# A change to a kernel

A Trainium2 kernel in Tile. Each change is traced through the code before it is run; then its result is given, and at the end why.

## The inputs

From the reference program:

~~~python
D_MODEL = 2048
BATCH = 1
SEQ = 256
DEPTH = 2
MEM_LEN = 256
N_HEADS = 12
MIX_WIDTH = 3 * D_MODEL // 4
HEAD_DIM = MIX_WIDTH // N_HEADS
DIFF_QK_DIM = HEAD_DIM // 2
N_KV_HEADS = 4
GQA_GROUP = N_HEADS // N_KV_HEADS
KV_WIDTH = N_KV_HEADS * HEAD_DIM
WINDOW = 128
BLOCK = 128
N_MEM_HEADS = 4
MEM_WIDTH = D_MODEL - MIX_WIDTH
MEM_HEAD_DIM = MEM_WIDTH // N_MEM_HEADS
D_FF = 4 * D_MODEL
N_BUCKETS = 32
MAX_DISTANCE = 128
RMS_EPS = 1e-6
NEG_INF = -1e30
N_LAYERS_A = (DEPTH + 1) // 2
N_LAYERS_B = DEPTH // 2
IN_A = 3 * MIX_WIDTH + MEM_WIDTH
IN_B = MIX_WIDTH + 2 * KV_WIDTH + MEM_WIDTH
kernel_name = "hybrid_diffattn_swa_sink_memxattn_encoder"
_drawn_inputs = setup_inputs
def setup_inputs(seed: int = 0) -> dict:
    key = jax.random.key(seed)
    ks = jax.random.split(key, 26)
    f32 = jnp.float32
    def w(k, shape, fan_in):
        return jax.random.normal(k, shape, f32) * fan_in ** -0.5
    def gain(k, shape):
        return 1.0 + 0.05 * jax.random.normal(k, shape, f32)
    x = jax.random.normal(ks[0], (BATCH, SEQ, D_MODEL), f32)
    mem = jax.random.normal(ks[1], (BATCH, MEM_LEN, D_MODEL), f32)
    offset = jax.random.randint(ks[2], (BATCH, 1), 0, 1024, dtype=jnp.int32)
    positions = offset + jnp.arange(SEQ, dtype=jnp.int32)[None, :]
    return {
        "x": x,
        "mem": mem,
        "positions": positions,
        "rel_bias": 0.5 * jax.random.normal(ks[3], (N_BUCKETS, N_HEADS), f32),
        "norm_attn": gain(ks[4], (DEPTH, D_MODEL)),
        "norm_mem": gain(ks[5], (DEPTH, D_MODEL)),
        "norm_mlp": gain(ks[6], (DEPTH, D_MODEL)),
        "w_in_a": w(ks[7], (N_LAYERS_A, D_MODEL, IN_A), D_MODEL),
        "a_q_norm": gain(ks[8], (N_LAYERS_A, DIFF_QK_DIM)),
        "a_k_norm": gain(ks[9], (N_LAYERS_A, DIFF_QK_DIM)),
        "a_lambda_q1": 0.1 * jax.random.normal(ks[10], (N_LAYERS_A, DIFF_QK_DIM), f32),
        "a_lambda_k1": 0.1 * jax.random.normal(ks[11], (N_LAYERS_A, DIFF_QK_DIM), f32),
        "a_lambda_q2": 0.1 * jax.random.normal(ks[12], (N_LAYERS_A, DIFF_QK_DIM), f32),
        "a_lambda_k2": 0.1 * jax.random.normal(ks[13], (N_LAYERS_A, DIFF_QK_DIM), f32),
        "a_subln": gain(ks[14], (N_LAYERS_A, HEAD_DIM)),
        "w_in_b": w(ks[15], (N_LAYERS_B, D_MODEL, IN_B), D_MODEL),
        "b_q_norm": gain(ks[16], (N_LAYERS_B, HEAD_DIM)),
        "b_k_norm": gain(ks[17], (N_LAYERS_B, HEAD_DIM)),
        "b_sink": 0.5 * jax.random.normal(ks[18], (N_LAYERS_B, N_HEADS), f32),
        "w_mem_kv": w(ks[19], (DEPTH, D_MODEL, 2 * MEM_WIDTH), D_MODEL),
        "m_q_norm": gain(ks[20], (DEPTH, MEM_HEAD_DIM)),
        "m_k_norm": gain(ks[21], (DEPTH, MEM_HEAD_DIM)),
        "w_out": w(ks[22], (DEPTH, MIX_WIDTH + MEM_WIDTH, D_MODEL), MIX_WIDTH + MEM_WIDTH),
        "w_up": w(ks[23], (DEPTH, D_MODEL, D_FF), D_MODEL),
        "w_down": w(ks[24], (DEPTH, D_FF, D_MODEL), D_FF),
    }
def setup_inputs(seed=0):
    import zlib
    import numpy as np
    out = dict(_drawn_inputs(seed))
    spreads = {}
    factors = {'norm_mem': 8.0,
     'a_lambda_q1': 8.0,
     'b_q_norm': 8.0,
     'b_k_norm': 8.0,
     'b_sink': 8.0,
     'm_q_norm': 8.0,
     'm_k_norm': 8.0,
     'a_lambda_q2': 3.134}
    for name, (base, spread) in spreads.items():
        noise = np.random.default_rng([zlib.crc32(name.encode()), seed]).standard_normal(out[name].shape)
        drawn = base * np.exp(spread * noise) if base else spread * noise
        out[name] = __import__('jax').numpy.asarray(drawn.astype(out[name].dtype))
    for name, factor in factors.items():
        out[name] = (out[name] * factor).astype(out[name].dtype)
    return out
~~~

## The kernel

This version passes the check below.

~~~python
import math
from collections import deque
from contextlib import ExitStack
import numpy as np
import concourse.bacc as bacc
import concourse.bass as bass
import concourse.tile as tile
from concourse import mybir
from concourse._compat import with_exitstack
from concourse.bass_utils import run_bass_kernel_spmd
from concourse.masks import make_identity
F32 = mybir.dt.float32
F32R = mybir.dt.float32r
BF16 = mybir.dt.bfloat16
I32 = mybir.dt.int32
AF = mybir.ActivationFunctionType
ALU = mybir.AluOpType
AX = mybir.AxisListType
P = 128
S = 256
D = 2048
KT = D // P
FF = 4 * D
EPS = 1e-6
NEG = -1e30
LOWEST = -3.0e38
LAM_INIT = 0.8 - 0.6 * math.exp(-0.3 * 0)
G_ATTN, G_MEM, G_MLP = 0, 2 * KT, 4 * KT
G_AQ, G_AK, G_BQ, G_BK = 96, 97, 98, 99
G_MQ, G_MK, G_SUB = 100, 102, 104
NG = 105
R_SINK = 256
NR = 268
@with_exitstack
def trunk(ctx: ExitStack, tc: tile.TileContext, xin, memin, pos, rel, gcol, rows,
          w_a, w_b, w_mem, w_out, w_up, w_down, out):
    nc = tc.nc
    cp = ctx.enter_context(tc.tile_pool(name="cp", bufs=1))
    wp = ctx.enter_context(tc.tile_pool(name="wp", bufs=4))
    xp = ctx.enter_context(tc.tile_pool(name="xp", bufs=1))
    tp = ctx.enter_context(tc.tile_pool(name="tp", bufs=1))
    pp = ctx.enter_context(tc.tile_pool(name="pp", bufs=4, space=bass.MemoryType.PSUM))
    dp = ctx.enter_context(tc.tile_pool(name="dp", bufs=1, space=bass.MemoryType.DRAM))
    uid = [0]
    def nm(s):
        uid[0] += 1
        return f"{s}{uid[0]}"
    def bank(tag="aux"):
        return pp.tile([P, 512], F32, tag=tag, name=nm(tag))
    def half(tag):
        return xp.tile([P, 2, 256], F32R, tag=tag, name=nm(tag), bufs=16 if tag == "x2" else 12)
    def blk(shape, dt):
        return xp.tile(shape, dt, tag="blk", name=nm("blk"), bufs=10)
    def big(shape):
        return xp.tile(shape, F32, tag="big", name=nm("big"), bufs=1)
    def t2k(shape, dt=F32):
        return tp.tile(shape, dt, tag="t2k", name=nm("t2k"), bufs=6)
    def t1k():
        return tp.tile([P, 256], F32, tag="t1k", name=nm("t1k"), bufs=4)
    def small(n):
        return tp.tile([P, n], F32, tag="sm", name=nm("sm"), bufs=24)
    def as32(t):
        return t.bitcast(F32)
    gc = cp.tile([P, NG], F32, name="gc")
    nc.sync.dma_start(gc, gcol)
    xT = cp.tile([P, KT, S], F32, name="xT")
    nc.scalar.preload_act_table_set("natural_log_exp_and_others")
    ident = cp.tile([P, P], F32, name="ident")
    make_identity(nc, ident)
    ones = cp.tile([P, P], F32, name="ones")
    nc.vector.memset(ones, 1.0)
    acc = cp.tile([P, S], F32, name="acc")
    r2 = cp.tile([P, S], F32, name="r2")
    gs = cp.tile([P, 5], F32, name="gs")
    neglam = cp.tile([P, 1], F32, name="neglam")
    rw = cp.tile([P, NR], F32, name="rw")
    def inv_sqrt(dst, src, n):
        y = small(n)
        nc.scalar.activation(y, src, AF.Ln)
        nc.scalar.activation(y, y, AF.Exp, scale=-0.5)
        e = small(n)
        nc.vector.tensor_tensor(e, y, y, op=ALU.mult)
        nc.vector.scalar_tensor_tensor(e, e, -0.5, src, op0=ALU.mult, op1=ALU.mult)
        nc.vector.scalar_tensor_tensor(dst, e, 1.5, y, op0=ALU.add, op1=ALU.mult)
    pending = deque()
    def tick(n=1):
        for _ in range(n if len(pending) < 24 else 2):
            if pending:
                pending.popleft()()
    def idle():
        pass
    def flush():
        while pending:
            pending.popleft()()
    def piece(src, parts=1):
        raw = wp.tile([P, 1024], F32, tag="raw", name=nm("raw"))
        hi = wp.tile([P, 1024], F32R, tag="hi", name=nm("hi"))
        lo = wp.tile([P, 1024], F32R, tag="lo", name=nm("lo"))
        n = 1024 // parts
        for i in range(parts):
            c = slice(i * n, (i + 1) * n)
            nc.sync.dma_start(raw[:, c], src[:, c])
            nc.scalar.copy(hi[:, c], raw[:, c])
            nc.vector.tensor_tensor(lo[:, c], raw[:, c], as32(hi)[:, c], op=ALU.subtract)
        return hi, lo
    def split_gain(hi, lo, src, g):
        nc.scalar.activation(hi, src, AF.Copy, scale=g)
        nc.vector.scalar_tensor_tensor(lo, src, g, as32(hi), op0=ALU.mult, op1=ALU.subtract)
    def split(hi, lo, src):
        nc.scalar.copy(hi, src)
        nc.vector.tensor_tensor(lo, src, as32(hi), op=ALU.subtract)
    def split_tok(hi, lo, src, g):
        split_gain(hi, lo, src, g)
    def make_x2(src, g, tag="x2"):
        t = half(tag)
        split_gain(t[:, 0, :], t[:, 1, :], src, g)
        return t
    def add_sq(k, src):
        if k == 0:
            nc.scalar.activation(acc, src, AF.Square)
        else:
            sq = t1k()
            nc.scalar.activation(sq, src, AF.Square)
            nc.gpsimd.tensor_tensor(acc, acc, sq, op=ALU.add)
    def tok_stats(st):
        ps = bank()
        for t in range(2):
            nc.tensor.matmul(ps[:, t:t + 1], lhsT=acc[:, t * P:(t + 1) * P], rhs=ones[:, 0:1], start=True, stop=True)
        e1 = small(2)
        nc.vector.tensor_scalar(e1, ps[:, 0:2], 1.0 / D, EPS, op0=ALU.mult, op1=ALU.add)
        nc.vector.tensor_scalar_mul(st[:, 0:2], e1, EPS)
        inv_sqrt(st[:, 2:4], e1, 2)
    def mlp_stats():
        ps = bank()
        nc.tensor.matmul(ps[:, 0:S], lhsT=ones, rhs=acc, start=True, stop=True)
        e1 = t1k()
        nc.vector.tensor_scalar(e1, ps[:, 0:S], 1.0 / D, EPS, op0=ALU.mult, op1=ALU.add)
        nc.vector.reciprocal(r2, e1)
    def chunk_tok(w, c, X2, before=None, parts=1):
        ps = [bank("mm") for _ in range(2)]
        for j in range(8):
            if before is not None:
                before(j)
            hi, lo = piece(w[c, j], parts if j < 2 else 1)
            for t in range(2):
                for kk in range(2):
                    k = 2 * j + kk
                    ws = slice(kk * 512, kk * 512 + 512)
                    xh = X2[k][:, 0, t * P:(t + 1) * P]
                    xl = X2[k][:, 1, t * P:(t + 1) * P]
                    nc.tensor.matmul(ps[t], lhsT=xh, rhs=hi[:, ws], start=(k == 0), stop=False)
                    nc.tensor.matmul(ps[t], lhsT=xl, rhs=hi[:, ws], start=False, stop=False)
                    nc.tensor.matmul(ps[t], lhsT=xh, rhs=lo[:, ws], start=False, stop=(k == KT - 1))
            tick()
        return ps
    def chunk_out(w, c, nj, x2_of, tag, steps=1, hold=0):
        ps = [bank(tag) for _ in range(4)]
        def mms(o, k, ws, hi, lo, x2):
            flat = x2.rearrange("p a s -> p (a s)")
            if k == 0:
                nc.tensor.matmul(ps[o], lhsT=hi[:, ws], rhs=flat, start=True, stop=False)
            nc.tensor.matmul(ps[o][:, 256:512], lhsT=lo[:, ws], rhs=x2[:, 0, :], start=False, stop=False)
            if k > 0:
                nc.tensor.matmul(ps[o], lhsT=hi[:, ws], rhs=flat, start=False, stop=(k == 2 * nj - 1))
        held = []
        for j in range(nj):
            hi, lo = piece(w[c, j])
            x2 = [x2_of(2 * j), x2_of(2 * j + 1)]
            if j >= nj - hold:
                held.append((j, hi, lo, x2))
                continue
            for kk in range(2):
                for o in range(4):
                    mms(o, 2 * j + kk, slice(kk * 512 + o * P, kk * 512 + (o + 1) * P), hi, lo, x2[kk])
            tick(steps)
        for o in range(4 if held else 0):
            for j, hi, lo, x2 in held:
                for kk in range(2):
                    mms(o, 2 * j + kk, slice(kk * 512 + o * P, kk * 512 + (o + 1) * P), hi, lo, x2[kk])
        return ps
    def norm_T(ps, st, nseg, g):
        dim = 512 // nseg
        qn = []
        ms = small(2 * nseg)
        rs = small(2 * nseg)
        for t in range(2):
            sq = t2k([P, 512])
            nc.scalar.activation(sq, ps[t], AF.Square)
            m = ms[:, t * nseg:(t + 1) * nseg]
            nc.vector.tensor_reduce(m, sq.rearrange("p (n d) -> p n d", d=dim), axis=AX.X, op=ALU.add)
            nc.vector.tensor_scalar(m, m, 1.0 / dim, st[:, t:t + 1], op0=ALU.mult, op1=ALU.add)
        inv_sqrt(rs, ms, 2 * nseg)
        for t in range(2):
            q = t2k([P, 512])
            nc.vector.tensor_tensor(q.rearrange("p (n d) -> p n d", d=dim), ps[t].rearrange("p (n d) -> p n d", d=dim),
                                    rs[:, t * nseg:(t + 1) * nseg].unsqueeze(2).broadcast_to([P, nseg, dim]), op=ALU.mult)
            qn.append(q)
        hi = blk([P, 4, S], F32R)
        lo = blk([P, 4, S], F32R)
        def tr(t):
            pt = bank()
            for h in range(4):
                nc.tensor.transpose(out=pt[:, h * P:(h + 1) * P], in_=qn[t][:, h * P:(h + 1) * P], identity=ident)
            v = pt.rearrange("p (h s) -> p h s", s=P)
            split_gain(hi[:, :, t * P:(t + 1) * P], lo[:, :, t * P:(t + 1) * P], v, g)
        pending.extendleft([lambda: tr(1), lambda: tr(0), idle])
        return hi, lo
    def val_f32(ps, st):
        v = blk([P, 2, 512], F32)
        for t in range(2):
            nc.scalar.activation(v[:, t, :], ps[t], AF.Copy, scale=st[:, 2 + t:3 + t])
        return v
    def val_split(ps, st):
        hi = blk([P, 2, 512], F32R)
        lo = blk([P, 2, 512], F32R)
        for t in range(2):
            split_tok(hi[:, t, :], lo[:, t, :], ps[t], st[:, 2 + t:3 + t])
        return hi, lo
    def transpose_p(p_of):
        pt = bank()
        for kt in range(2):
            for qt in range(2):
                nc.tensor.transpose(out=pt[:, kt * S + qt * P:kt * S + (qt + 1) * P], in_=p_of(qt)[:, kt * P:(kt + 1) * P], identity=ident)
        return pt
    def diff_head(hl, qT, kT, v, bias, H2, hg):
        box = {}
        def scores():
            box["s"] = []
            m = small(4)
            nm_ = small(4)
            sm = small(4)
            ps = [bank(), bank()]
            for qt in range(2):
                qs = slice(qt * P, (qt + 1) * P)
                for a, b in ((0, 0), (0, 1), (1, 0)):
                    for c in range(2):
                        r = slice(c * 64, c * 64 + 64)
                        nc.tensor.matmul(ps[c][:, qt * S:(qt + 1) * S], lhsT=qT[a][r, hl, qs], rhs=kT[b][r, hl, :],
                                         start=(a + b == 0), stop=(a == 1))
            for qt in range(2):
                s = t2k([P, 2, S])
                for c in range(2):
                    i = c * 2 + qt
                    nc.vector.tensor_tensor_reduce(s[:, c, :], ps[c][:, qt * S:(qt + 1) * S], bias[:, hg, qt, :], 1.0, LOWEST,
                                                   ALU.add, ALU.max, m[:, i:i + 1])
                    nc.vector.tensor_scalar_mul(nm_[:, i:i + 1], m[:, i:i + 1], -1.0)
                    nc.scalar.activation(s[:, c, :], s[:, c, :], AF.Exp, bias=nm_[:, i:i + 1], scale=1.0, accum_out=sm[:, i:i + 1])
                box["s"].append(s)
            box["sm"] = sm
        def values():
            sm = box["sm"]
            rec = small(2)
            nc.vector.reciprocal(rec, sm[:, 2:4])
            rho = small(2)
            nc.vector.scalar_tensor_tensor(rho, sm[:, 0:2], neglam[:, 0:1], rec, op0=ALU.mult, op1=ALU.mult)
            for qt in range(2):
                s = box["s"][qt]
                nc.vector.scalar_tensor_tensor(s[:, 0, :], s[:, 1, :], rho[:, qt:qt + 1], s[:, 0, :], op0=ALU.mult, op1=ALU.add)
            pt = transpose_p(lambda qt: box["s"][qt][:, 0, :])
            aT = t2k([P, 512])
            nc.scalar.copy(aT, pt)
            box["aT"] = aT
        def mix():
            sm = box["sm"]
            aT = box["aT"]
            po = bank()
            ss = small(2)
            for qt in range(2):
                o = po[:, qt * P:(qt + 1) * P]
                for kt in range(2):
                    nc.tensor.matmul(o, lhsT=aT[:, kt * S + qt * P:kt * S + (qt + 1) * P], rhs=v[:, kt, hl * P:(hl + 1) * P],
                                     start=(kt == 0), stop=(kt == 1))
                junk = t1k()
                nc.scalar.activation(junk[:, 0:P], o, AF.Square, accum_out=ss[:, qt:qt + 1])
            s2 = small(2)
            nc.vector.scalar_tensor_tensor(s2, sm[:, 0:2], EPS, sm[:, 0:2], op0=ALU.mult, op1=ALU.mult)
            nc.vector.scalar_tensor_tensor(ss, ss, 1.0 / P, s2, op0=ALU.mult, op1=ALU.add)
            rs = small(2)
            inv_sqrt(rs, ss, 2)
            on = t1k()
            nc.vector.tensor_tensor(on.rearrange("p (a e) -> p a e", e=P), po[:, 0:S].rearrange("p (a e) -> p a e", e=P),
                                    rs.unsqueeze(2).broadcast_to([P, 2, P]), op=ALU.mult)
            box["on"] = on
        def finish():
            pt = bank()
            for qt in range(2):
                nc.tensor.transpose(out=pt[:, qt * P:(qt + 1) * P], in_=box["on"][:, qt * P:(qt + 1) * P], identity=ident)
            t = half("h2")
            split_gain(t[:, 0, :], t[:, 1, :], pt[:, 0:S], gs[:, 4:5])
            H2[hg] = t
        return scores, values, mix, finish
    def plain_head(hl, kl, qT, kT, v, bias, sink, H2, hg, tag):
        box = {}
        def scores():
            ps = bank()
            for qt in range(2):
                qs = slice(qt * P, (qt + 1) * P)
                o = ps[:, qt * S:(qt + 1) * S]
                nc.tensor.matmul(o, lhsT=qT[0][:, hl, qs], rhs=kT[0][:, kl, :], start=True, stop=False)
                nc.tensor.matmul(o, lhsT=qT[0][:, hl, qs], rhs=kT[1][:, kl, :], start=False, stop=False)
                nc.tensor.matmul(o, lhsT=qT[1][:, hl, qs], rhs=kT[0][:, kl, :], start=False, stop=True)
            s = t2k([P, 2, S])
            nmx = small(2)
            sm = small(2)
            if bias is not None:
                m = small(2)
                for qt in range(2):
                    nc.vector.tensor_tensor_reduce(s[:, qt, :], ps[:, qt * S:(qt + 1) * S], bias[:, hg, qt, :], 1.0, LOWEST,
                                                   ALU.add, ALU.max, m[:, qt:qt + 1])
                nc.vector.tensor_scalar(nmx, m, sink, -1.0, op0=ALU.max, op1=ALU.mult)
                src = s
            else:
                src = ps.rearrange("p (a k) -> p a k", k=S)
                nc.vector.tensor_reduce(nmx, src, axis=AX.X, op=ALU.max, negate=True)
            for qt in range(2):
                nc.scalar.activation(s[:, qt, :], src[:, qt, :], AF.Exp, bias=nmx[:, qt:qt + 1], scale=1.0, accum_out=sm[:, qt:qt + 1])
            if sink is not None:
                es = small(2)
                nc.scalar.activation(es, nmx, AF.Exp, bias=sink, scale=1.0)
                nc.vector.tensor_tensor(sm, sm, es, op=ALU.add)
            rec = small(2)
            nc.vector.reciprocal(rec, sm)
            for qt in range(2):
                nc.vector.tensor_scalar_mul(s[:, qt, :], s[:, qt, :], rec[:, qt:qt + 1])
            box["s"] = s
        def values():
            pt = transpose_p(lambda qt: box["s"][:, qt, :])
            ah = t2k([P, 512], F32R)
            al = t2k([P, 512], F32R)
            split(ah, al, pt)
            box["a"] = (ah, al)
        def finish():
            ah, al = box["a"]
            po = bank()
            o = po[:, 0:S]
            es = slice(kl * P, (kl + 1) * P)
            for kt in range(2):
                ks = slice(kt * S, (kt + 1) * S)
                nc.tensor.matmul(o, lhsT=v[0][:, kt, es], rhs=ah[:, ks], start=(kt == 0), stop=False)
                nc.tensor.matmul(o, lhsT=v[0][:, kt, es], rhs=al[:, ks], start=False, stop=False)
                nc.tensor.matmul(o, lhsT=v[1][:, kt, es], rhs=ah[:, ks], start=False, stop=(kt == 1))
            t = half(tag)
            split(t[:, 0, :], t[:, 1, :], o)
            H2[hg] = t
        return scores, values, finish
    def pipeline(heads):
        n = len(heads)
        ns = len(heads[0])
        for i in range(n + ns - 1):
            for s in range(ns):
                h = i - s
                if 0 <= h < n:
                    pending.append(heads[h][s])
    bkt = dp.tile([4, 64 * S], BF16, name="bkt")
    bsv = dp.tile([P, 12 * 2 * S], F32, name="bsv")
    tabs = {}
    def bias_buckets0():
        pq = t1k().bitcast(I32)
        nc.sync.dma_start(pq, pos.rearrange("(a s) -> a s", a=1).broadcast_to([P, S]))
        pk = small(2).bitcast(I32)
        nc.sync.dma_start(pk, pos.rearrange("(t p) -> p t", p=P))
        dl = t2k([P, 2, S], I32)
        for t in range(2):
            nc.gpsimd.tensor_tensor(dl[:, t, :], pk[:, t:t + 1].broadcast_to([P, S]), pq, op=ALU.subtract)
        f = t2k([P, 2, S])
        nc.vector.tensor_copy(f, dl)
        n = t2k([P, 2, S])
        tabs["fn"] = (f, n)
        nc.vector.scalar_tensor_tensor(n, f, -1.0, f, op0=ALU.mult, op1=ALU.max)
    def bias_buckets1():
        f, n = tabs["fn"]
        b = t2k([P, 2, S])
        tabs["b"] = b
        nc.vector.tensor_scalar_min(b, n, 8.0)
        for thr in (12, 16, 23, 32):
            nc.vector.scalar_tensor_tensor(b, n, float(thr), b, op0=ALU.is_ge, op1=ALU.add)
    def bias_buckets2():
        f, n = tabs["fn"]
        b = tabs["b"]
        for thr in (46, 64, 91):
            nc.vector.scalar_tensor_tensor(b, n, float(thr), b, op0=ALU.is_ge, op1=ALU.add)
        nc.vector.tensor_scalar(f, f, 0.0, 16.0, op0=ALU.is_gt, op1=ALU.mult)
        bb = t1k().bitcast(BF16).rearrange("p (t k) -> p t k", k=S)
        nc.vector.tensor_tensor(bb, b, f, op=ALU.add)
        nc.sync.dma_start(bkt.rearrange("(t g) (r k) -> (g r) t k", t=2, k=S), bb)
    def bias_table():
        tab = cp.tile([P, 48], F32, name="tab")
        nc.vector.memset(tab, 0.0)
        for g in range(4):
            nc.sync.dma_start(tab[32 * g:32 * g + 32, 12 * g:12 * g + 12], rel)
        parts = []
        for i in range(3):
            part = cp.tile([P, 48], BF16, name=f"tab{i}")
            nc.vector.tensor_copy(part, tab)
            if i < 2:
                nc.vector.tensor_tensor(tab, tab, part, op=ALU.subtract)
            parts.append(part)
        it = cp.tile([P, 1], I32, name="iti")
        for g in range(4):
            nc.gpsimd.iota(it[32 * g:32 * g + 32, :], pattern=[[0, 1]], base=0, channel_multiplier=1)
        itf = cp.tile([P, 1], F32, name="itf")
        nc.vector.tensor_copy(itf, it)
        tabs["parts"], tabs["iota"] = parts, itf
    def bias_hot(i):
        bc = blk([P, 2048], BF16)
        for g in range(4):
            nc.sync.dma_start(bc[32 * g:32 * g + 32, :], bkt[g:g + 1, i * 2048:i * 2048 + 2048].broadcast_to([32, 2048]))
        oh = blk([P, 8, S], BF16)
        nc.vector.tensor_scalar(oh.rearrange("p r q -> p (r q)"), bc, tabs["iota"][:, 0:1], None, op0=ALU.is_equal)
        tabs[i] = oh
    def bias_rows(i, bias):
        oh = tabs[i]
        for qt in range(2):
            ps = bank()
            for r in range(8):
                for n, part in enumerate(tabs["parts"]):
                    nc.tensor.matmul(ps[:, r * 48:(r + 1) * 48], lhsT=oh[:, r, qt * P:(qt + 1) * P], rhs=part, start=(n == 0), stop=(n == 2))
            (nc.scalar.copy if qt else nc.vector.tensor_copy)(
                bias[:, :, qt, :].rearrange("p h (g r) -> p h g r", r=64)[:, :, :, 8 * i:8 * i + 8],
                ps[:, 0:384].rearrange("p (r g h) -> p h g r", g=4, h=12))
    def bias_save(bias):
        nc.sync.dma_start(bsv, bias.rearrange("p h t k -> p (h t k)"))
    def bias_load():
        bias = big([P, 12, 2, S])
        nc.sync.dma_start(bias.rearrange("p h t k -> p (h t k)"), bsv)
        a = bias[:, :, 0, P:S]
        nc.gpsimd.affine_select(out=a, in_=a, pattern=[[0, 12], [-1, P]], compare_op=ALU.is_ge, fill=NEG, base=0, channel_multiplier=1)
        b = bias[:, :, 1, 0:P]
        nc.gpsimd.affine_select(out=b, in_=b, pattern=[[0, 12], [1, P]], compare_op=ALU.is_ge, fill=NEG, base=0, channel_multiplier=-1)
        return bias
    def scalars():
        nc.sync.dma_start(rw, rows.broadcast_to([P, NR]))
        lv = rw[:, 0:256].rearrange("p (a b d) -> p a b d", a=2, b=2)
        pr = t1k()[:, 0:128].rearrange("p (a d) -> p a d", a=2)
        nc.vector.tensor_tensor(pr, lv[:, :, 0, :], lv[:, :, 1, :], op=ALU.mult)
        lm = small(2)
        nc.vector.tensor_reduce(lm, pr, axis=AX.X, op=ALU.add)
        le = small(2)
        nc.scalar.activation(le, lm, AF.Exp)
        nc.vector.tensor_tensor(neglam, le[:, 1:2], le[:, 0:1], op=ALU.subtract)
        nc.vector.tensor_scalar_add(neglam, neglam, -LAM_INIT)
        nc.vector.tensor_scalar_mul(gs[:, 0:1], gc[:, G_AQ:G_AQ + 1], 64 ** -0.5)
        nc.vector.tensor_scalar_mul(gs[:, 1:2], gc[:, G_BQ:G_BQ + 1], 128 ** -0.5)
        nc.vector.tensor_scalar_mul(gs[:, 2:4], gc[:, G_MQ:G_MQ + 2], 128 ** -0.5)
        nc.vector.tensor_scalar_mul(gs[:, 4:5], gc[:, G_SUB:G_SUB + 1], 1.0 - LAM_INIT)
    mst = cp.tile([P, 4], F32, name="mst")
    def mem_part(layer, qm, H2):
        M2 = [None] * KT
        box = {}
        def before(j):
            if j % 2 == 0:
                raw = wp.tile([P, 4, S], F32, tag="raw", name=nm("raw"))
                nc.sync.dma_start(raw, memin[:, 512 * j:512 * j + 1024].rearrange("p (k s) -> p k s", s=S))
                box["raw"] = raw
            for k in (2 * j, 2 * j + 1):
                src = box["raw"][:, k % 4, :]
                M2[k] = make_x2(src, gc[:, G_MEM + layer * KT + k:G_MEM + layer * KT + k + 1])
                if layer == 0:
                    add_sq(k, src)
        ps = chunk_tok(w_mem[layer], 0, M2, before)
        if layer == 0:
            tok_stats(mst)
        kT = norm_T(ps, mst, 4, gc[:, G_MK + layer:G_MK + layer + 1])
        vbox = [None, None]
        heads = [plain_head(h, h, qm, kT, vbox, None, None, H2, 12 + h, "x2") for h in range(4)]
        for h in range(4):
            pending.append(heads[h][0])
        ps = chunk_tok(w_mem[layer], 1, M2)
        flush()
        vbox[0], vbox[1] = val_split(ps, mst)
        pipeline([h[1:] for h in heads])
    def out_proj(layer, H2):
        X2 = [None] * KT
        for c in range(4):
            ps = chunk_out(w_out[layer], c, 8, lambda k: H2[k], "mm" if c % 2 == 0 else "aux", 2)
            for o in range(4):
                d = 4 * c + o
                t = t1k()
                nc.vector.tensor_tensor(t, ps[o][:, 256:512], xT[:, d, :], op=ALU.add)
                nc.vector.tensor_tensor(xT[:, d, :], ps[o][:, 0:256], t, op=ALU.add)
                X2[d] = make_x2(xT[:, d, :], gc[:, G_MLP + layer * KT + d:G_MLP + layer * KT + d + 1])
                add_sq(d, xT[:, d, :])
        return X2
    def mlp(layer, X2, last):
        hT = []
        wide = big([P, 6, 4, S])
        for c in range(16):
            ps = chunk_out(w_up[layer], c, 8, lambda k: X2[k], "mm" if c % 2 == 0 else "aux")
            if c == 0:
                mlp_stats()
            ht = wide[:, c] if c < 6 else blk([P, 4, S], F32)
            for o in range(4):
                t = t1k()
                nc.scalar.copy(t, ps[o][:, 256:512])
                nc.vector.tensor_tensor(t, ps[o][:, 0:256], t, op=ALU.add)
                nc.vector.scalar_tensor_tensor(ht[:, o, :], t, 0.0, t, op0=ALU.max, op1=ALU.mult)
            hT.append(ht)
        N2 = [None] * KT
        def h2_of(k):
            t = half("h2")
            split(t[:, 0, :], t[:, 1, :], hT[k // 4][:, k % 4, :])
            return t
        for c in range(4):
            ps = chunk_out(w_down[layer], c, 32, h2_of, "mm" if c % 2 == 0 else "aux", hold=2 if last and c == 3 else 0)
            for o in range(4):
                d = 4 * c + o
                t = t1k()
                nc.scalar.copy(t, ps[o][:, 256:512])
                nc.vector.tensor_tensor(t, ps[o][:, 0:256], t, op=ALU.add)
                nc.vector.tensor_tensor(t, t, r2, op=ALU.mult)
                nc.vector.tensor_tensor(xT[:, d, :], xT[:, d, :], t, op=ALU.add)
                if last:
                    nc.sync.dma_start(out[:, d * S:(d + 1) * S], xT[:, d, :])
                else:
                    N2[d] = make_x2(xT[:, d, :], gc[:, G_ATTN + KT + d:G_ATTN + KT + d + 1])
                    add_sq(d, xT[:, d, :])
        return N2
    X2 = [None] * KT
    st0 = cp.tile([P, 4], F32, name="st0")
    def first(j):
        nc.sync.dma_start(xT[:, 2 * j:2 * j + 2, :], xin[:, 512 * j:512 * j + 512].rearrange("p (k s) -> p k s", s=S))
        for k in (2 * j, 2 * j + 1):
            X2[k] = make_x2(xT[:, k, :], gc[:, G_ATTN + k:G_ATTN + k + 1])
            if k > 1:
                add_sq(k - 2, xT[:, k - 2, :])
    bias = big([P, 12, 2, S])
    pending.extend([idle] * 5 + [scalars, bias_buckets0, bias_buckets1, bias_buckets2, bias_table])
    for i in range(9):
        if i < 8:
            pending.append(lambda i=i: bias_hot(i))
        if i > 0:
            pending.append(lambda i=i: bias_rows(i - 1, bias))
    pending.append(lambda: bias_save(bias))
    H2 = [None] * KT
    for g in range(3):
        ps = chunk_tok(w_a, 6 + g, X2, first if g == 0 else None, 2 if g == 0 else 1)
        if g == 0:
            for k in (KT - 2, KT - 1):
                add_sq(k, xT[:, k, :])
            tok_stats(st0)
        v = val_f32(ps, st0)
        ps = chunk_tok(w_a, g, X2)
        qT = norm_T(ps, st0, 8, gs[:, 0:1])
        ps = chunk_tok(w_a, 3 + g, X2)
        kT = norm_T(ps, st0, 8, gc[:, G_AK:G_AK + 1])
        pipeline([diff_head(h, qT, kT, v, bias, H2, 4 * g + h) for h in range(4)])
    ps = chunk_tok(w_a, 9, X2)
    qm = norm_T(ps, st0, 4, gs[:, 2:3])
    mem_part(0, qm, H2)
    X2 = out_proj(0, H2)
    flush()
    X2 = mlp(0, X2, False)
    st1 = cp.tile([P, 4], F32, name="st1")
    H2 = [None] * KT
    bias = bias_load()
    ps = chunk_tok(w_b, 3, X2)
    tok_stats(st1)
    kT = norm_T(ps, st1, 4, gc[:, G_BK:G_BK + 1])
    ps = chunk_tok(w_b, 4, X2)
    vv = val_split(ps, st1)
    for g in range(3):
        ps = chunk_tok(w_b, g, X2)
        qT = norm_T(ps, st1, 4, gs[:, 1:2])
        pipeline([plain_head(h, (4 * g + h) // 3, qT, kT, vv, bias, rw[:, R_SINK + 4 * g + h:R_SINK + 4 * g + h + 1], H2, 4 * g + h, "h2")
                  for h in range(4)])
    ps = chunk_tok(w_b, 5, X2)
    qm = norm_T(ps, st1, 4, gs[:, 3:4])
    mem_part(1, qm, H2)
    X2 = out_proj(1, H2)
    flush()
    mlp(1, X2, True)
def _pieces(w):
    n, k, m = w.shape
    return np.ascontiguousarray(
        w.reshape(n, k // 256, 2, P, m // 512, 512).transpose(0, 4, 1, 3, 2, 5)).reshape(n, m // 512, k // 256, P, 1024)
def _cols(v):
    n, d = v.shape
    return v.reshape(n * (d // P), P).T
def _feature_major(x):
    return np.ascontiguousarray(x.reshape(S, KT, P).transpose(2, 1, 0)).reshape(P, KT * S)
def kernel(**inputs):
    a = {k: np.asarray(v) for k, v in inputs.items()}
    two = lambda v: np.concatenate([v, v], axis=1).T
    gcol = np.concatenate(
        [_cols(a["norm_attn"]), _cols(a["norm_mem"]), _cols(a["norm_mlp"]), two(a["a_q_norm"]), two(a["a_k_norm"]),
         a["b_q_norm"].T, a["b_k_norm"].T, a["m_q_norm"].T, a["m_k_norm"].T, a["a_subln"].T], axis=1)
    rows = np.concatenate([a["a_lambda_q1"], a["a_lambda_k1"], a["a_lambda_q2"], a["a_lambda_k2"], a["b_sink"]], axis=1)
    arrays = {
        "xin": _feature_major(a["x"][0]),
        "memin": _feature_major(a["mem"][0]),
        "pos": a["positions"].reshape(S),
        "rel": a["rel_bias"],
        "gcol": gcol,
        "rows": rows,
        "w_a": _pieces(a["w_in_a"])[0],
        "w_b": _pieces(a["w_in_b"])[0],
        "w_mem": _pieces(a["w_mem_kv"]),
        "w_out": _pieces(a["w_out"]),
        "w_up": _pieces(a["w_up"]),
        "w_down": _pieces(a["w_down"]),
    }
    nc = bacc.Bacc("TRN2", target_bir_lowering=False, num_devices=1)
    feed, args = {}, []
    for name, v in arrays.items():
        v = np.ascontiguousarray(v)
        feed[f"in_{name}"] = v
        args.append(nc.dram_tensor(f"in_{name}", v.shape, mybir.dt.from_np(v.dtype), kind="ExternalInput").ap())
    out = nc.dram_tensor("out", (P, KT * S), F32, kind="ExternalOutput").ap()
    with tile.TileContext(nc) as tc:
        trunk(tc, *args, out)
    r = run_bass_kernel_spmd(nc, [feed], core_ids=[0])
    y = np.asarray(r.results[0]["out"]).reshape(P, KT, S)
    return np.ascontiguousarray(y.transpose(2, 1, 0)).reshape(1, S, D)
~~~

## The check

Each version is built for the chip and then run in the instruction-level simulator with its race detector on. The run must end, and the outputs must be finite and agree with the reference within bounds. A version can fail by a data race, a semaphore race, a deadlock, NaN or inf, wrong values, a read of memory that it has not written, or a refusal by the build. The simulator fills memory that was never written with NaN and refuses most reads of bytes that still belong to an earlier tile. Tile gives a tile its slot at its first write; tiles of one tag take their slots in the order in which the code first writes them, while other ready work may be reordered; a deadlock over slots is found when the kernel is built. The race detector takes semaphore waits and drains, with what follows from them, as order. Queue order serves between TensorE's matmuls and transposes, except in the row-tile case below; on another engine it does not order a compute instruction's write after an earlier compute instruction's read, whatever the distance. It also counts as data races, when nothing orders them, two engines on one PSUM bank and 32-partition quadrant, reads included; two matmuls from different row tiles of one tiling mode into one bank and quadrant; and two Pool instructions in which different Q7 cores both read or both write the same 16 partitions, the cores being counted from each operand's start partition. A wait on an engine's compute instruction covers its earlier compute instructions. Most reads of SBUF or PSUM bytes last written under another tensor's name are refused, padding included.

## Change 1, to the kernel above

~~~diff
--- before.py
+++ after.py
@@ -24,6 +24,8 @@
 EPS = 1e-6
 NEG = -1e30
 LOWEST = -3.0e38
+GAP = 4
+WAIT = 2
 LAM_INIT = 0.8 - 0.6 * math.exp(-0.3 * 0)
 G_ATTN, G_MEM, G_MLP = 0, 2 * KT, 4 * KT
 G_AQ, G_AK, G_BQ, G_BK = 96, 97, 98, 99
@@ -82,16 +84,31 @@
         nc.vector.tensor_tensor(e, y, y, op=ALU.mult)
         nc.vector.scalar_tensor_tensor(e, e, -0.5, src, op0=ALU.mult, op1=ALU.mult)
         nc.vector.scalar_tensor_tensor(dst, e, 1.5, y, op0=ALU.add, op1=ALU.mult)
-    pending = deque()
+    tasks = []
+    clock = [0]
+    class Task:
+        def __init__(self, stages, after=(), wait=0):
+            self.stages = deque(stages)
+            self.after = list(after)
+            self.ready = clock[0] + wait
+            tasks.append(self)
+        def can(self):
+            return all(not t.stages for t in self.after)
+        def step(self):
+            self.stages.popleft()()
+            self.ready = clock[0] + GAP
+            if not self.stages:
+                tasks.remove(self)
     def tick(n=1):
-        for _ in range(n if len(pending) < 24 else 2):
-            if pending:
-                pending.popleft()()
-    def idle():
-        pass
+        clock[0] += 1
+        for _ in range(n):
+            for t in tasks:
+                if t.ready <= clock[0] and t.can():
+                    t.step()
+                    break
     def flush():
-        while pending:
-            pending.popleft()()
+        while tasks:
+            next(t for t in tasks if t.can()).step()
     def piece(src, parts=1):
         raw = wp.tile([P, 1024], F32, tag="raw", name=nm("raw"))
         hi = wp.tile([P, 1024], F32R, tag="hi", name=nm("hi"))
@@ -203,8 +220,8 @@
                 nc.tensor.transpose(out=pt[:, h * P:(h + 1) * P], in_=qn[t][:, h * P:(h + 1) * P], identity=ident)
             v = pt.rearrange("p (h s) -> p h s", s=P)
             split_gain(hi[:, :, t * P:(t + 1) * P], lo[:, :, t * P:(t + 1) * P], v, g)
-        pending.extendleft([lambda: tr(1), lambda: tr(0), idle])
-        return hi, lo
+        task = Task([lambda: (tr(0), tr(1))], wait=WAIT)
+        return (hi, lo), task
     def val_f32(ps, st):
         v = blk([P, 2, 512], F32)
         for t in range(2):
@@ -343,14 +360,6 @@
             split(t[:, 0, :], t[:, 1, :], o)
             H2[hg] = t
         return scores, values, finish
-    def pipeline(heads):
-        n = len(heads)
-        ns = len(heads[0])
-        for i in range(n + ns - 1):
-            for s in range(ns):
-                h = i - s
-                if 0 <= h < n:
-                    pending.append(heads[h][s])
     bkt = dp.tile([4, 64 * S], BF16, name="bkt")
     bsv = dp.tile([P, 12 * 2 * S], F32, name="bsv")
     tabs = {}
@@ -402,11 +411,10 @@
         nc.vector.tensor_copy(itf, it)
         tabs["parts"], tabs["iota"] = parts, itf
     def bias_hot(i):
-        bc = blk([P, 2048], BF16)
-        for g in range(4):
-            nc.sync.dma_start(bc[32 * g:32 * g + 32, :], bkt[g:g + 1, i * 2048:i * 2048 + 2048].broadcast_to([32, 2048]))
         oh = blk([P, 8, S], BF16)
-        nc.vector.tensor_scalar(oh.rearrange("p r q -> p (r q)"), bc, tabs["iota"][:, 0:1], None, op0=ALU.is_equal)
+        hot = oh.rearrange("p r q -> p (r q)")
+        nc.sync.dma_start(hot, bkt[:, i * 2048:(i + 1) * 2048].unsqueeze(1).broadcast_to([4, 32, 2048]))
+        nc.vector.tensor_scalar(hot, hot, tabs["iota"][:, 0:1], None, op0=ALU.is_equal)
         tabs[i] = oh
     def bias_rows(i, bias):
         oh = tabs[i]
@@ -444,7 +452,7 @@
         nc.vector.tensor_scalar_mul(gs[:, 2:4], gc[:, G_MQ:G_MQ + 2], 128 ** -0.5)
         nc.vector.tensor_scalar_mul(gs[:, 4:5], gc[:, G_SUB:G_SUB + 1], 1.0 - LAM_INIT)
     mst = cp.tile([P, 4], F32, name="mst")
-    def mem_part(layer, qm, H2):
+    def mem_part(layer, qm, qd, H2):
         M2 = [None] * KT
         box = {}
         def before(j):
@@ -455,20 +463,22 @@
             for k in (2 * j, 2 * j + 1):
                 src = box["raw"][:, k % 4, :]
                 M2[k] = make_x2(src, gc[:, G_MEM + layer * KT + k:G_MEM + layer * KT + k + 1])
-                if layer == 0:
-                    add_sq(k, src)
+            if layer == 0 and j % 2 == 0:
+                for k in range(2 * j, 2 * j + 4):
+                    add_sq(k, box["raw"][:, k % 4, :])
+            if layer == 0 and j == 7:
+                tok_stats(mst)
         ps = chunk_tok(w_mem[layer], 0, M2, before)
-        if layer == 0:
-            tok_stats(mst)
-        kT = norm_T(ps, mst, 4, gc[:, G_MK + layer:G_MK + layer + 1])
+        kT, kd = norm_T(ps, mst, 4, gc[:, G_MK + layer:G_MK + layer + 1])
         vbox = [None, None]
         heads = [plain_head(h, h, qm, kT, vbox, None, None, H2, 12 + h, "x2") for h in range(4)]
-        for h in range(4):
-            pending.append(heads[h][0])
+        for h in heads:
+            Task(h[:1], (qd, kd))
         ps = chunk_tok(w_mem[layer], 1, M2)
         flush()
         vbox[0], vbox[1] = val_split(ps, mst)
-        pipeline([h[1:] for h in heads])
+        for h in heads:
+            Task(h[1:])
     def out_proj(layer, H2):
         X2 = [None] * KT
         for c in range(4):
@@ -524,13 +534,10 @@
             if k > 1:
                 add_sq(k - 2, xT[:, k - 2, :])
     bias = big([P, 12, 2, S])
-    pending.extend([idle] * 5 + [scalars, bias_buckets0, bias_buckets1, bias_buckets2, bias_table])
-    for i in range(9):
-        if i < 8:
-            pending.append(lambda i=i: bias_hot(i))
-        if i > 0:
-            pending.append(lambda i=i: bias_rows(i - 1, bias))
-    pending.append(lambda: bias_save(bias))
+    for f in (scalars, bias_buckets0, bias_buckets1, bias_buckets2, bias_table):
+        prep = Task([f], tasks[-1:], wait=5)
+    rows_done = [Task([lambda i=i: bias_hot(i), lambda i=i: bias_rows(i, bias)], [prep], wait=11) for i in range(8)]
+    Task([lambda: bias_save(bias)], rows_done)
     H2 = [None] * KT
     for g in range(3):
         ps = chunk_tok(w_a, 6 + g, X2, first if g == 0 else None, 2 if g == 0 else 1)
@@ -540,13 +547,14 @@
             tok_stats(st0)
         v = val_f32(ps, st0)
         ps = chunk_tok(w_a, g, X2)
-        qT = norm_T(ps, st0, 8, gs[:, 0:1])
+        qT, qd = norm_T(ps, st0, 8, gs[:, 0:1])
         ps = chunk_tok(w_a, 3 + g, X2)
-        kT = norm_T(ps, st0, 8, gc[:, G_AK:G_AK + 1])
-        pipeline([diff_head(h, qT, kT, v, bias, H2, 4 * g + h) for h in range(4)])
+        kT, kd = norm_T(ps, st0, 8, gc[:, G_AK:G_AK + 1])
+        for h in range(4):
+            Task(diff_head(h, qT, kT, v, bias, H2, 4 * g + h), [qd, kd] + rows_done)
     ps = chunk_tok(w_a, 9, X2)
-    qm = norm_T(ps, st0, 4, gs[:, 2:3])
-    mem_part(0, qm, H2)
+    qm, qd = norm_T(ps, st0, 4, gs[:, 2:3])
+    mem_part(0, qm, qd, H2)
     X2 = out_proj(0, H2)
     flush()
     X2 = mlp(0, X2, False)
@@ -555,17 +563,18 @@
     bias = bias_load()
     ps = chunk_tok(w_b, 3, X2)
     tok_stats(st1)
-    kT = norm_T(ps, st1, 4, gc[:, G_BK:G_BK + 1])
+    kT, kd = norm_T(ps, st1, 4, gc[:, G_BK:G_BK + 1])
     ps = chunk_tok(w_b, 4, X2)
     vv = val_split(ps, st1)
     for g in range(3):
         ps = chunk_tok(w_b, g, X2)
-        qT = norm_T(ps, st1, 4, gs[:, 1:2])
-        pipeline([plain_head(h, (4 * g + h) // 3, qT, kT, vv, bias, rw[:, R_SINK + 4 * g + h:R_SINK + 4 * g + h + 1], H2, 4 * g + h, "h2")
-                  for h in range(4)])
+        qT, qd = norm_T(ps, st1, 4, gs[:, 1:2])
+        for h in range(4):
+            n = 4 * g + h
+            Task(plain_head(h, n // 3, qT, kT, vv, bias, rw[:, R_SINK + n:R_SINK + n + 1], H2, n, "h2"), [qd, kd])
     ps = chunk_tok(w_b, 5, X2)
-    qm = norm_T(ps, st1, 4, gs[:, 3:4])
-    mem_part(1, qm, H2)
+    qm, qd = norm_T(ps, st1, 4, gs[:, 3:4])
+    mem_part(1, qm, qd, H2)
     X2 = out_proj(1, H2)
     flush()
     mlp(1, X2, True)
~~~

### Trace

1. Hunks in order.
- `GAP = 4`, `WAIT = 2`: constants only.
- `pending` becomes `Task`, `clock`, `tick`, `flush`. This decides where every head and bias stage is written, and so the order of first writes in tags "t2k", "sm", "t1k", "aux", "blk", "h2".
- `norm_T`: both transposes become one task, and the return is `(hi, lo), task`.
- `pipeline` is removed.
- `bias_hot`: one "blk" tile instead of two, one broadcast DMA of `bkt`, and an in-place compare.
- `mem_part`: the squares are moved, `tok_stats(mst)` runs at j = 7, and heads become tasks.
- Bias preparation becomes tasks with `rows_done`.
- Call sites in both layers: `qd`, `kd` and `Task(...)`.

2. Clock. `chunk_tok` ticks 8 times, so group 0 spans ticks 1–8 (w_a 6), 9–16 (w_a 0) and 17–24 (w_a 3). Group 1 starts with 25–32 and 33–40.
- `wait=5` gives scalars at 5, buckets0–2 at 6, 7, 8 and bias_table at 9. `tasks[-1:]` is evaluated before the new task appends itself, so the chain is right.
- `wait=11`: hot0–hot3 at 11–14, each ready 4 later. rows0–rows3 run at 15–18, hot4–hot7 at 19–22, rows4–rows7 at 23–26, and save at 27.
- The group 0 q task was made at 16 (ready 18) but stands later in the list, so it runs at 28. The k task (ready 26) runs at 29.

3. Do "blk" tiles (10 slots) overflow in that stretch? The first writes are v, then hot0–3 (5 live); after rows0–3 come hot4–7, again 5 live. At tick 28 q hi/lo are written, by which time all hots have been read; v, q and k make 5, and the next v makes 6. A slot comes at first write, so the early `blk()` calls in `norm_T` hold nothing. Closed.

4. Does the new DMA put the right rows in the right partitions? `bkt[:, i*2048:...]` is [4, 2048]; `.unsqueeze(1).broadcast_to([4, 32, 2048])` walks g, then 32 copies, then 2048. Against a [128, 2048] destination, partition 32g + r gets row g, as the four old DMAs gave. Both sides count 262,144 elements, although the printed shapes are [4, 32, 2048] and [128, 2048]; whether the builder wants equal ranks is not visible in the code. The repeat is in the source, and the Trainium skill's DMA page says a source may repeat. The SBUF side is a plain 2-D tile. A small doubt remains about the build only.

5. In-place compare: `nc.vector.tensor_scalar(hot, hot, ...)` reads and writes identical bf16 elements at the same addresses. The 2-port hazard on the VectorE page is for partial overlap with a shift; there is none here. The values 0..31 and 0/1 are exact in bf16. Closed.

6. Head stages. `diff_head` returns scores, values, mix, finish; the four tasks wait on `[qd, kd] + rows_done`. All are satisfied after tick 29, and their own `ready` is 24.
- 30: head 0 scores, then ready 34.
- 31: head 1 scores (ready 35). 32: head 2 scores (ready 36).
- 33: head 0 is not ready; head 3 has `ready` 24, so head 3 scores.
- 34: head 0 values. 35–37: values of heads 1, 2, 3. 38: head 0 mix.
So all four scores stages are written before any values stage.

7. "t2k" has `bufs=6`. Each scores stage first-writes two tiles, `s = t2k([P, 2, S])` for qt = 0 and 1, kept in `box["s"]` until `values` has transposed them. Heads 0, 1 and 2 take all six slots (the q tiles of `norm_T` are dead after ticks 28–29). Head 3's first s tile is the seventh live one and needs a slot of head 0. In the old `pipeline` order scores 0, scores 1, values 0, scores 2, only four s tiles and one aT were live. The slots can be freed only by `values`, written one tick later.

8. Can the scheduler resolve this by moving `values` of head 0 forward? Taking "t2k" and the PSUM banks alone, yes: values 0 needs one "aux" bank for `pt`; head 3's scores hold two of four; the transposes finish and head 0's s tiles go free. `aT` of head 0 comes after s of head 3 in the tag and would use a slot of head 1, whose `pt` fits the fourth bank. No cycle in those two tags.

9. Does "sm" close a cycle? In head 3's scores the first instruction is `nc.vector.tensor_tensor_reduce(s[:, c, :], ..., m[:, i:i + 1])`: it is the first write of both its s tile and its `m = small(4)`, tag "sm". `values` of head 0 begins with `rec = small(2)` and `nc.vector.reciprocal(rec, sm[:, 2:4])`, also tag "sm" and written later in the code. Tiles of one tag are first written in code order, so:
- `rec` of head 0 comes after `m`, `nm_` and `sm` of head 3;
- `m` of head 3 needs the instruction that waits for an s slot;
- that slot needs head 0's s released, which needs the transposes in `transpose_p`;
- those read s[:, 0, :] after the `scalar_tensor_tensor` with `rho`, which reads `rec`.
The circle closes. The 24 slots of "sm" do not help, since it is order and not space that holds `rec`. Heads 1 and 2 cannot release theirs either: their `rec` is later still. Nothing else holds a "t2k" slot at that point. This is a deadlock over slots, found in the build.

10. Remaining places. `mem_part`: at even j, `add_sq` takes k = 2j..2j+3 from one raw tile, covering 0..15 with k = 0 first; at j = 7 `acc` is complete (k = 12..15 done at j = 6) before `tok_stats(mst)`. Closed.

11. `out_proj` needs H2[12] at j = 6. With two steps per tick, values run at ticks 1 and 2, finishes at 5 and 6 (ready 5 and 6), and the tick after j = 5 is the sixth. All four entries are set just in time. Closed.

12. Plain heads hold one s each: four scores make four live, then `ah`, `al` of head 0 fill six; their `values` touches no "sm" tile, and head 0's s is released by its transposes. No cycle like step 9 there. `flush` empties groups before `val_split`, and every `after` lies earlier in the list, so `next` finds a task.

13. Weighing. The slot cycle at tick 33, between head 3's scores and head 0's values, follows from six "t2k" slots, eight s tiles and the shared "sm" order; it holds on any schedule that keeps first writes in tag order. The shape form of the `bias_hot` DMA is only a possible earlier refusal. The forecast is a deadlock found by the build.

Verdict before the run: it deadlocks (chance of passing: 14 in 100).

### Result

The version deadlocked.

~~~text
DeadlockException: Deadlock detected!
Tile t2k232_1507 (needed by I-1508, InstCustomDveAnt from kernel.py::261) is waiting for a slot of tag 't2k' of pool 'tp' (bufs=6); all of that tag's slots are held by t2k199_1355, t2k200_1362, t2k209_1404, t2k210_1411, t2k219_1453, t2k220_1460.
Tile mm363_2021 (needed by I-2029, InstMatmult from kernel.py::168) is waiting for a slot of tag 'mm' of pool 'pp' (bufs=4); all of that tag's slots are held by mm222_1470, mm223_1471, mm308_1791, mm309_1792.
Tile hi394_2172 (needed by I-2175, InstTensorCopy from kernel.py::120) is waiting for a slot of tag 'hi' of pool 'wp' (bufs=4); all of that tag's slots are held by hi366_2024, hi369_2042, hi374_2074, hi384_2123.
Tile raw430_2336 (needed by I-2339, InstDMACopy from kernel.py::119) is waiting for a slot of tag 'raw' of pool 'wp' (bufs=4); all of that tag's slots are held by raw393_2171, raw403_2220, raw413_2269, raw420_2300.
If the tiles on a line above must be live at the same time, raise bufs= for their tag or give some of them another tag.
  line 618, in kernel: with tile.TileContext(nc) as tc:
~~~

## Trying a fix

Step 9 found this fault. In the first line t2k232_1507 is head 3's first `s`, needed by I-1508, its `tensor_tensor_reduce`. The six holders, t2k199_1355 to t2k220_1460, are the `s` pairs of heads 0, 1 and 2.

~~~diff
--- before.py
+++ after.py
@@ -265,10 +265,11 @@
                 box["s"].append(s)
             box["sm"] = sm
-        def values():
-            sm = box["sm"]
             rec = small(2)
             nc.vector.reciprocal(rec, sm[:, 2:4])
             rho = small(2)
             nc.vector.scalar_tensor_tensor(rho, sm[:, 0:2], neglam[:, 0:1], rec, op0=ALU.mult, op1=ALU.mult)
+            box["rho"] = rho
+        def values():
+            rho = box["rho"]
             for qt in range(2):
                 s = box["s"][qt]
~~~

With `rec` and `rho` first written in `scores`, head 0's transposes need only an "aux" bank, and can free its `s` pair for head 3. Four waiting heads hold eight "sm" tiles (`sm` and `rho`), under 24. The arithmetic is unchanged. The risk is a hidden second fault: layer B and `out_proj` exceed six "t2k" tiles in code order, though their releases need no "sm" tile, and four `on` tiles fill "t1k" beside `add_sq`. A pass is likelier than not. Chance of passing: 77 in 100.

The patched version passed the check.

The run confirms that moving `rec` and `rho` into `scores` opens the circle with four scores in a row. It does not test the forecast's tile counts, nor any hunk alone, and the patched version was not run on a chip. The patch cures the fault for the check, whose build no longer stops. It gives up no part of the change, only "sm" slots: `rho` waits until `values`. No other printed place needs mending.

## Why change 1 failed

The deciding rule is the check's: tiles of one tag are first written in code order. A stage that frees slots must therefore not need, before it can free them, a tile whose tag order puts it behind the blocked instruction. Before the change, `pipeline` wrote `values` of head 0 ahead of the scores of head 2, so its `rec` came early in "sm" and at most four `s` tiles were live.

On a chip. The build stops while the instructions are being ordered, so no program exists and nothing reaches a chip.

The trace in hindsight. Step 9 decided it, on the schedule of steps 2 and 6. Of the circle, the message shows only the wait for a "t2k" slot; its other three lines are waits in the tags "mm", "hi" and "raw". The "sm" link came from the tag-order rule, and the run bears it out: the patched version keeps the spacing and the six slots, takes only `rec` and `rho` out of `values`, and passes. Step 9 misspeaks when it calls the `tensor_tensor_reduce` the first instruction of head 3's scores, since the matmuls into `ps` come before it; it is the first write of `s` and `m`. Step 4's doubt about the [4, 32, 2048] source is settled by the pass. Step 12 counted the plain heads only as far as head 0's `ah` and `al`; the patched version keeps `GAP = 4` there, and it passed.

To carry over. When a fixed task order becomes a spaced one, write out the ticks and count tiles per tag until the stage that frees them. Then check whether that stage, before it can free them, must first write a tile whose tag has an earlier tile that is first written by the blocked instruction or by one that waits for it.
